# A change to a kernel

A Trainium2 kernel in raw Bass. Each change is traced through the code before it is run; then its result is given, and at the end why.

## The inputs

From the reference program:

~~~python
D_MODEL = 2048
BATCH = 1
SEQ = 256
DEPTH = 1
CHUNK = 64
EPS = 1e-6
GLA_HEADS = 4
GLA_WIDTH = D_MODEL // 2
GLA_DV = GLA_WIDTH // GLA_HEADS
GLA_DK = GLA_DV // 2
GLA_QK = GLA_HEADS * GLA_DK
GLA_GATE_RANK = 16
GLA_TAU = 16.0
MLSTM_HEADS = 4
MLSTM_WIDTH = D_MODEL - GLA_WIDTH
MLSTM_DV = MLSTM_WIDTH // MLSTM_HEADS
MLSTM_DK = MLSTM_DV // 2
MLSTM_QK = MLSTM_HEADS * MLSTM_DK
CONV_WIDTH = 4
IN_SPLITS = (GLA_QK, GLA_QK, GLA_WIDTH, GLA_WIDTH, GLA_GATE_RANK,
             MLSTM_QK, MLSTM_QK, MLSTM_WIDTH, MLSTM_WIDTH, MLSTM_HEADS, MLSTM_HEADS)
IN_COLS = sum(IN_SPLITS)
PEER_HEADS = 8
N_KEYS = 128
N_EXPERTS = N_KEYS * N_KEYS
PEER_QDIM = 256
PEER_TOPK = 16
PEER_BLOCK = 128
PLE_DIM = 256
kernel_name = "hybrid_gla_mlstm_peer_ple"
_drawn_inputs = setup_inputs
def setup_inputs(seed: int = 0) -> dict:
    key = jax.random.key(seed)
    ks = jax.random.split(key, 24)
    f32 = jnp.float32
    def nrm(k, shape, scale):
        return jax.random.normal(k, shape, f32) * scale
    def gain(k, shape):
        return 1.0 + 0.02 * jax.random.normal(k, shape, f32)
    return {
        "x": nrm(ks[0], (BATCH, SEQ, D_MODEL), 1.0),
        "p": nrm(ks[1], (DEPTH, BATCH, SEQ, PLE_DIM), 1.0),
        "norm_mix": gain(ks[2], (DEPTH, D_MODEL)),
        "w_in": nrm(ks[3], (DEPTH, D_MODEL, IN_COLS), D_MODEL ** -0.5),
        "gla_gate_up": nrm(ks[4], (DEPTH, GLA_GATE_RANK, GLA_QK), GLA_GATE_RANK ** -0.5),
        "gla_gate_bias": nrm(ks[5], (DEPTH, GLA_QK), 0.1),
        "gla_norm": gain(ks[6], (DEPTH, GLA_WIDTH)),
        "mlstm_conv_w": nrm(ks[7], (DEPTH, CONV_WIDTH, 2 * MLSTM_QK), CONV_WIDTH ** -0.5),
        "mlstm_conv_b": nrm(ks[8], (DEPTH, 2 * MLSTM_QK), 0.02),
        "mlstm_igate_bias": nrm(ks[9], (DEPTH, MLSTM_HEADS), 0.1),
        "mlstm_fgate_bias": 3.0 + 3.0 * jax.random.uniform(ks[10], (DEPTH, MLSTM_HEADS), f32),
        "mlstm_norm": gain(ks[11], (DEPTH, MLSTM_WIDTH)),
        "w_out": nrm(ks[12], (DEPTH, GLA_WIDTH + MLSTM_WIDTH, D_MODEL), (GLA_WIDTH + MLSTM_WIDTH) ** -0.5),
        "norm_ffn": gain(ks[13], (DEPTH, D_MODEL)),
        "peer_query": nrm(ks[14], (DEPTH, D_MODEL, PEER_HEADS * PEER_QDIM), D_MODEL ** -0.5),
        "peer_sub_keys": nrm(ks[15], (DEPTH, PEER_HEADS, 2, N_KEYS, PEER_QDIM // 2), (PEER_QDIM // 2) ** -0.5),
        "peer_u": nrm(ks[16], (DEPTH, N_EXPERTS, D_MODEL), D_MODEL ** -0.5),
        "peer_v": nrm(ks[17], (DEPTH, N_EXPERTS, D_MODEL), 0.5),
        "norm_ple": gain(ks[18], (DEPTH, D_MODEL)),
        "w_ple": nrm(ks[19], (DEPTH, PLE_DIM, D_MODEL), PLE_DIM ** -0.5),
        "w_ple_gate": nrm(ks[20], (DEPTH, D_MODEL, D_MODEL), D_MODEL ** -0.5),
        "norm_final": gain(ks[21], (D_MODEL,)),
    }
def setup_inputs(seed=0):
    import zlib
    import numpy as np
    out = dict(_drawn_inputs(seed))
    spreads = {}
    factors = {'gla_norm': 24.06,
     'mlstm_conv_b': 3.103,
     'mlstm_igate_bias': 64.0,
     'mlstm_norm': 26.463,
     'norm_ple': 200.0,
     'norm_final': 21.194,
     'norm_ffn': 9.271}
    for name, (base, spread) in spreads.items():
        noise = np.random.default_rng([zlib.crc32(name.encode()), seed]).standard_normal(out[name].shape)
        drawn = base * np.exp(spread * noise) if base else spread * noise
        out[name] = __import__('jax').numpy.asarray(drawn.astype(out[name].dtype))
    for name, factor in factors.items():
        out[name] = (out[name] * factor).astype(out[name].dtype)
    return out
~~~

## The kernel

This version passes the check below. Parts that the changes do not touch are left out, as marked.

~~~python
from contextlib import ExitStack
import concourse.bass as bass
from concourse import mybir
F32 = mybir.dt.float32
F32R = mybir.dt.float32r
BF16 = mybir.dt.bfloat16
I32 = mybir.dt.int32
U32 = mybir.dt.uint32
U8 = mybir.dt.uint8
ALU = mybir.AluOpType
ACT = mybir.ActivationFunctionType
AXX = mybir.AxisListType.X
P = 128
def build(nc, x, p, norm_mix, w_in, gate_up, gate_bias, gla_norm, conv_w, conv_b, ig_bias, fg_bias,
          mlstm_norm, w_out, norm_ffn, peer_query, sub_keys, peer_u, peer_v, norm_ple, w_ple,
          w_ple_gate, norm_final, out):
    _, S, D = x.shape
    NB = S // P
    KT = D // P
    CW = 512
    NQ = 4
    KQ = KT // NQ
# ... lines 23 to 26 left out
    DV = gla_norm.shape[1] // H
# ... lines 28 to 33 left out
    G = NB * PH
    PLE = p.shape[3]
    LEVELS = P.bit_length() - 1
    DEEP = 4
# ... lines 38 to 44 left out
    ND = D // CW
# ... lines 46 to 50 left out
    with ctx:
# ... lines 52 to 70 left out
        raw = next_to("raw", [P, NQ, KQ, CW], F32)
        off_w = used[0]
        w_hi = next_to("w_hi", [P, 2, KQ, CW], F32R)
# ... lines 74 to 78 left out
        ident = next_to("ident", [P, P], F32)
# ... lines 80 to 83 left out
        zero16 = next_to("zero16", [P, CW], BF16)
        diag = next_to("diag", [P, DEEP, P], F32)
        stat = next_to("stat", [P, 64], F32)
        nwt = next_to("nwt", [P, 8], F32)
# ... lines 88 to 97 left out
        tfp = next_to("tfp", [P, 2, KT // 2, P], F32)
# ... lines 99 to 109 left out
        ones = next_to("ones", [P, 1], F32)
# ... lines 111 to 173 left out
        def pair(name):
            return ctx.enter_context(nc.psum_tensor(name, [P, 2 * CW], F32))
        acc = [pair("acc0"), pair("acc1")]
# ... lines 177 to 183 stand in the diff
        hi_first, hi_done, lo_done, slice_used = sem("hi_first"), sem("hi_done"), sem("lo_done"), sem("slice_used")
        acc_free = [sem(f"acc_free{i}") for i in range(2)]
# ... lines 186 to 191 stand in the diff
        smw_hi, smw_lo, sm_ready, smt_ready = sem("smw_hi"), sem("smw_lo"), sem("sm_ready"), sem("smt_ready")
        abs_ready, softp = sem("abs_ready"), sem("softp")
        diff_ready, decay_ready, qk_ready = sem("diff_ready"), sem("decay_ready"), sem("qk_ready")
# ... lines 195 to 219 left out
        u_free, v_free = sem("u_free"), sem("v_free")
# ... lines 221 to 238 left out
        def mix_of(name):
            if name in ("tG2", "tG3"):
                return acc[int(name[-1]) - 2]
            return mix[M[name] % 2]
        def wait_mix(eng, name):
            eng.wait_ge(mix_ready, M[name] + 1)
        def free_sem(name):
            return mix_free[M[name] % 2]
        def take_mix(pe, name):
            m = M[name]
            if m >= n_before_peer and m < n_before_peer + 2:
                pe.wait_ge(peer_taken, 1)
# ... lines 251 to 265 stand in the diff
        last_rows = [(False, 0), (False, 1), (True, 0), (False, 2), (True, 1), (False, 3), (True, 2), (False, 4),
                     (True, 3), (False, 5), (True, 4), (False, 6), (True, 5), (True, 6), (True, 7), (False, 7)]
        L0 = 11
        PH_NO = {"A": 0, "B": 1, "G": 2}
# ... lines 270 to 274 left out
        def tokens_of(phase):
# ... lines 276 to 282 left out
        def query_slice(c, q):
            if c == ND - 1:
                return (qw_t[:, 0], qw_t[:, 1], qw_x[:, :, :], qw_n[:, :, :])[q]
            return (qw_u, qw_v, raw)[c][:, q, :, :]
        first_set = 1 - M["tQ3"] % 2
        first_q, first_sc = mix[first_set][:, 0:2 * P], mix[first_set][:, CW:CW + 2 * NK]
        def q_bank(hh):
            return (mix[1 - first_set] if hh in (2, 3) else acc[0])[:, (hh % 2) * CW:(hh % 2 + 1) * CW]
        def score_bank(hh):
            return acc[1][:, (hh % 2) * CW:(hh % 2 + 1) * CW]
        def qt_of(hh):
            return qt[:, 2 * (hh % 2):2 * (hh % 2) + 2, :]
# ... lines 295 to 306 stand in the diff
                        for q in range(NQ):
                            sp.wait_ge(lo_done, g * NQ + q - NQ + 1)
                            sp.dma_start(raw[:, q, :, :], quarter[q][:, :, col]).then_inc(raw_in[q], 16)
                    with sp.Fori(0, n) as c:
# ... lines 311 to 320 stand in the diff
                sp.dma_start(wsm[:, :, RANK:NSM], wv[:, :, GATES:GATES + 2 * H]).then_inc(wsm_in, 16)
                sp.dma_start(gup[:, :], gate_up[0]).then_inc(gup_in, 16)
                sp.dma_start(gbias[:, 0:1], ig_bias.rearrange("a h -> h a")).then_inc(gb_in, 16)
                sp.dma_start(gbias[:, 1:2], fg_bias.rearrange("a h -> h a")).then_inc(gb_in, 16)
# ... lines 325 to 331 left out
                def query_load(c, q, done):
                    sp.dma_start(query_slice(c, q), quarters[q][:, :, c * CW:(c + 1) * CW]).then_inc(done, 16)
                stream(w_out[0], gB, 2, 0)
                sp.wait_ge(tlo_done, 8)
# ... lines 336 to 338 left out
                for q in range(NQ):
                    sp.wait_ge(lo_done, (gG - 1) * NQ + q + 1)
                    query_load(2, q, q_in[2])
                sp.wait_ge(slice_used, NQ * gG)
                for q in range(NQ):
                    query_load(1, q, q_in[1])
                sp.wait_ge(keyst_ready, 1)
                for q in range(NQ - 1):
                    query_load(3, q, q_in[3])
                sp.wait_ge(xn2_ready, 1)
                query_load(3, NQ - 1, q_in[3])
                sp.wait_ge(q_ready, PH)
                sp.dma_start(nrow[0:1, :], norm_ffn).then_inc(row_in, 16)
                quarter = slices(w_ple_gate[0])
                for q in range(NQ):
                    if q == NQ // 2:
                        sp.wait_ge(v_in[DEEP - 1], 16 * ((TOPK // DEEP) * (G - 1) + len(pe_picks) // DEEP))
                    sp.wait_ge(q_ready, PH)
                    sp.dma_start(raw[:, q, :, :], quarter[q][:, :, 0:CW]).then_inc(raw_in[q], 16)
                stream(w_ple_gate[0], gG + 1, ND - 1, CW)
                for b in range(NB):
                    sp.wait_ge(out_rest[b], 1)
                    sp.dma_start(out[0, b * P:(b + 1) * P, HALF:], hn[:, b, HALF:]).then_inc(out_done, 16)
                    sp.wait_ge(out_ready[b], 1)
                    sp.dma_start(out[0, b * P:(b + 1) * P, 0:HALF], hn[:, b, 0:HALF]).then_inc(out_done, 16)
                sp.wait_ge(out_done, 16 * 2 * NB)
            @block.gpsimd
            def _(pool):
                nc.gpsimd.memset(ident[:, :], 0.0)
# ... lines 368 to 380 stand in the diff
                                        base=0, pattern=[[1, P]], channel_multiplier=-1)
                nc.gpsimd.affine_select(out=sel[:, :, :], in_=sel[:, :, :], compare_op=ALU.not_equal, fill=1.0,
                                        base=0, pattern=[[-1, H], [0, P]], channel_multiplier=1)
                pool.drain().then_inc(const_ready, 1)
                pool.wait_ge(tlo_done, 8)
# ... lines 386 to 389 left out
                nc.gpsimd.tensor_copy(i16[:, :], ti[:, 0, :]).then_inc(const_ready, 1)
# ... lines 391 to 394 left out
                def step(g, e, up, down, lead=0):
# ... lines 396 to 408 left out
                    for i in range(TOPK + lead):
                        if up and i < TOPK:
                            k = i
                            pool.wait_ge(u_free, g * TOPK + k + 1)
# ... lines 413 to 416 left out
                        if down and i >= lead:
                            k = i - lead
                            pool.wait_ge(v_free, (g - 1) * TOPK + k + 1)
# ... lines 420 to 423 left out
                def row_u(g, e, k):
                    pool.wait_ge(u_free, g * TOPK + k + 1)
# ... lines 426 to 428 left out
                def row_v(g, e, k):
                    pool.wait_ge(v_free, g * TOPK + k + 1)
# ... lines 431 to 484 left out
                for for_pe, j in last_rows:
                    k = (pe_picks if for_pe else dve_picks)[j]
                    if for_pe:
                        pool.wait_ge(v_free, (G - 1) * TOPK + j + 1)
                    elif j < DEEP:
                        pool.wait_ge(u_free, G * TOPK + j + 1)
# ... lines 491 to 500 left out
            def _(act):
                def rms_square(src, junk, phase_no, b):
                    act.activation(junk, src, ACT.Square, accum_out=stat[:, 2 * phase_no + b:2 * phase_no + b + 1]).then_inc(ssq_ready, 1)
                def rms_sqrt(n, lo, hi):
                    act.wait_ge(var_ready, n)
                    act.activation(stat[:, 16 + lo:16 + hi], stat[:, 8 + lo:8 + hi], ACT.Sqrt).then_inc(sqrt_ready, 1)
                def t_hi_part(phase, items=range(4)):
                    no = PH_NO[phase]
                    for i in items:
                        act.wait_ge(tf_ready, 4 * no + i + 1)
                        act.activation(part(tokens_of(phase)[0], phase, i), staged(phase, i), ACT.Copy).then_inc(thi_done, 1)
                def split_hi(s):
                    g, q = s // NQ, s % NQ
                    act.wait_ge(raw_in[q], 16 * (g + 1))
# ... lines 515 to 518 left out
                    act.activation(high_of(s), raw[:, q, :, :], ACT.Copy).then_inc(hi_done, 1)
                def copy_out(g, dst, func):
                    act.wait_ge(slice_used, NQ * (g + 1))
                    for b in range(NB):
                        ins = act.activation(dst[:, b, :], acc_view(g)[:, b, :], func, scale=stat[:, 16 + b:17 + b])
                    ins.then_inc(acc_free[g % 2], 1)
                def acc_view(g):
# ... lines 526 to 532 stand in the diff
                rows(pF, norm_ffn.rearrange("a (k p) -> (a k) p", p=P), KT)
# ... lines 534 to 548 stand in the diff
                        act.wait_ge(abs_ready, n + 1)
                        act.activation(e, e, ACT.Exp, scale=-1.0)
                    act.drain()
                    for e, lnv in pieces:
                        act.activation(lnv, e, ACT.Ln, bias=1.0).then_inc(softp, 1)
                dests = {4: (gv[:, :, 0:CW], ACT.Copy), 5: (gv[:, :, CW:2 * CW], ACT.Copy),
                         6: (mv[:, :, 0:CW], ACT.Copy), 7: (mv[:, :, CW:2 * CW], ACT.Copy),
                         8: (y[:, :, 0:CW], ACT.Silu), 9: (y[:, :, CW:2 * CW], ACT.Silu),
                         10: (y[:, :, W2:W2 + CW], ACT.Sigmoid), 11: (y[:, :, W2 + CW:2 * W2], ACT.Sigmoid)}
                def put_out(g):
                    if g == 4:
                        act.wait_ge(src_ready, NB)
# ... lines 561 to 579 left out
                def head_sqrt(no, col):
                    act.wait_ge(hvar_ready, no)
                    act.activation(stat[:, col:col + 8], stat[:, col:col + 8], ACT.Sqrt).then_inc(hsqrt_ready, 1)
# ... lines 583 to 589 left out
                def act_slot(s):
                    if s == 2:
                        rms_square(h[:, 0, :], y[:, 0, :], 0, 0)
                        act.wait_ge(wsm_in, 32)
                        act.activation(wsm_hl[:, :, 0:NSM], wsm[:, :, :], ACT.Copy).then_inc(smw_hi, 1)
# ... lines 595 to 601 left out
                    if s in (18, 19):
                        act.drain()
                        act.wait_ge(const_ready, 1)
# ... lines 605 to 625 left out
                    if s == 47:
                        t_hi_part("B", (0, 1))
                for g in range(NA):
# ... lines 629 to 634 stand in the diff
                split_hi(NQ * gB)
                put_out(NA - 1)
                split_hi(NQ * gB + 1)
                t_hi_part("B", (2, 3))
# ... lines 639 to 649 left out
                def take_first_query():
                    act.wait_ge(q_first, 1)
                    act.activation(qt_of(0)[:, :, 0:P], first_q.rearrange("p (a t) -> p a t", t=P), ACT.Copy).then_inc(qt_first, 1)
                def take_second_query():
                    act.wait_ge(q_second, 1)
                    act.activation(qt_of(1)[:, :, 0:P], q_bank(1).rearrange("p (a t) -> p a t", t=S)[:, :, 0:P],
                                   ACT.Copy).then_inc(qt_second, 1)
# ... lines 657 to 660 left out
                def take_query(hh):
# ... lines 662 to 664 left out
                    first = P if hh < 2 else 0
                    act.activation(qt_of(hh)[:, :, first:], q_bank(hh).rearrange("p (a t) -> p a t", t=S)[:, :, first:],
                                   ACT.Copy).then_inc(qt_ready, 1)
# ... lines 668 to 676 left out
                def gelu_of(g):
                    act.wait_ge(u_free, DEEP + TOPK * (g + 1))
                    act.activation(act_a[:, :], dots[:, :], ACT.Gelu_apprx_tanh).then_inc(gelu_ready, 1)
                def first_gelu():
                    act.wait_ge(u_free, DEEP + FIRST)
                    act.activation(act_a[:, 0:FIRST], dots[:, 0:FIRST], ACT.Gelu_apprx_tanh).then_inc(gelu_half, 1)
                def other_gelu():
                    act.wait_ge(u_free, DEEP + TOPK)
                    act.activation(act_a[:, FIRST:], dots[:, FIRST:], ACT.Gelu_apprx_tanh).then_inc(gelu_ready, 1)
                def first_diags(picks):
# ... lines 687 to 690 left out
                    for k in picks:
                        act.wait_ge(v_free, k + 1)
                        act.activation(diag[:, k % DEEP, :], ident[:, :], ACT.Copy, scale=wgt[:, k:k + 1]).then_inc(diag_ready, 1)
                def diags(g, picks=range(TOPK)):
                    if picks[0] == 0:
                        act.wait_ge(w_ready, g + 1)
                    for k in picks:
                        act.wait_ge(v_free, g * TOPK + k + 1)
                        act.activation(diag[:, k % DEEP, :], ident[:, :], ACT.Copy, scale=wgt[:, k:k + 1]).then_inc(diag_ready, 1)
                def take_ple(c):
                    wait_mix(act, f"pl{c}")
                    act.activation(ple_tile(c), mix_of(f"pl{c}")[:, :].rearrange("p (b n) -> p b n", b=NB), ACT.Copy).then_inc(free_sem(f"pl{c}"), 1)
# ... lines 703 to 748 left out
                for j, k in enumerate(pe_picks):
# ... lines 750 to 753 left out
                    act.wait_ge(v_free, (G - 1) * TOPK + j + 1)
                    act.activation(diag[:, j % DEEP, :], ident[:, :], ACT.Copy, scale=wgt[:, k:k + 1]).then_inc(diag_ready, 1)
                act.wait_ge(v_free, DEEP + (G - 1) * TOPK + 6)
# ... lines 757 to 768 left out
                for g in range(gG, gG + ND):
                    for q in range(NQ):
                        if g * NQ + q >= NQ * gG + 3:
                            split_hi(g * NQ + q)
                        if (g, q) == (gG, 2):
                            act.wait_ge(h_ready, 2 * NB)
                            act.wait_ge(tlo_done, 12)
# ... lines 776 to 786 left out
                for b in range(NB):
# ... lines 788 to 795 left out
                    act.activation(hn[:, b, HALF:], hn[:, b, HALF:], ACT.Copy, scale=stat[:, 22 + b:23 + b]).then_inc(out_rest[b], 1)
            @block.vector
            def _(dve):
                V = nc.vector
                def rms_scale(n, ssq_count, lo, hi):
                    dve.wait_ge(ssq_ready, ssq_count)
                    v, r, t = stat[:, 8 + lo:8 + hi], stat[:, 16 + lo:16 + hi], nwt[:, 0:hi - lo]
                    V.tensor_scalar(v, stat[:, lo:hi], 1.0 / D, EPS, ALU.mult, ALU.add).then_inc(var_ready, 1)
# ... lines 804 to 816 left out
                def t_scale(phase, gain, i):
                    name = f"t{phase}{i}"
                    dve.drain()
# ... lines 820 to 826 stand in the diff
                    dve.drain().then_inc(w_done, 1)
                def t_lo_part(phase, i):
                    dve.wait_ge(thi_done, 4 * PH_NO[phase] + i + 1)
                    hi, lo = tokens_of(phase)
                    V.tensor_tensor(part(lo, phase, i), staged(phase, i), part(hi, phase, i).bitcast(F32),
                                    ALU.subtract).then_inc(tlo_done, 1)
                def split_lo(s):
                    q = s % NQ
                    dve.wait_ge(hi_done, s + 1)
                    if s >= NQ * gG + 3:
                        dve.wait_ge(slice_used, s - 2)
                    elif 2 <= s < NQ * gG:
# ... lines 839 to 859 stand in the diff
                def small_steps(i):
                    m = mix_of(("sm", "smt", "z")[i])
                    wait_mix(dve, ("sm", "smt", "z")[i])
# ... lines 863 to 905 left out
                def differences(lv):
                    if lv >= 2:
                        dve.wait_ge(mix_ready, M[f"lv{lv - 2}"] + 1)
# ... lines 909 to 920 left out
                def take_level(name, lv):
                    wait_mix(dve, name)
                    if name == f"lv{LEVELS}":
                        V.tensor_copy(stx[:, :, :], mix_of(name)[:, 0:H * P].rearrange("p (h t) -> p h t", t=P)).then_inc(free_sem(name), 1)
                        return
                    V.copy_predicated(st[:, :, :, :].rearrange("p b h t -> p (b h) t"),
                                      mask[:, lv, :].unsqueeze(1).to_broadcast([P, NB * H, P]),
                                      mix_of(name)[:, :].rearrange("p (n t) -> p n t", t=P)).then_inc(free_sem(name), 1)
# ... lines 929 to 955 left out
                def copy_heads(name, dst):
                    b = int(name[-1])
                    wait_mix(dve, name)
                    V.tensor_copy(dst[:, b, :], mix_of(name)[:, :]).then_inc(free_sem(name), 1)
# ... lines 960 to 966 left out
                def token_scales():
                    rms_scale(1, 2, 0, 2)
                    for b in range(NB):
                        V.tensor_scalar(diag[:, b, :], ident[:, :], stat[:, 16 + b:17 + b], None, ALU.mult).then_inc(src_ready, 1)
# ... lines 971 to 976 left out
                def dve_slot(s):
# ... lines 978 to 981 left out
                    if s == 4:
                        wait_mix(dve, "rsb")
                        V.tensor_copy(rs_row, mix_of("rsb")[:, 0:S]).then_inc(free_sem("rsb"), 1)
# ... lines 985 to 1006 left out
                    if s == L0 + 3:
                        wait_mix(dve, "cols")
                        V.tensor_copy(stat[:, 40:56], mix_of("cols")[:, 0:16]).then_inc(free_sem("cols"), 1)
# ... lines 1010 to 1023 left out
                    if s == 35:
# ... lines 1025 to 1027 left out
                        V.scalar_tensor_tensor(sv, mix_of("ps")[:, :], KSC, sv, ALU.mult, ALU.mult).then_inc(free_sem("ps"), 1)
                        wait_mix(dve, "psx")
                        sv = stx2[:, :, :].rearrange("p h t -> p (h t)")
                        V.scalar_tensor_tensor(sv, mix_of("psx")[:, 0:H * P], KSC, sv, ALU.mult, ALU.mult).then_inc(free_sem("psx"), 1)
# ... lines 1032 to 1034 left out
                    if s == 37:
                        dn = small[:, 16:24]
                        wait_mix(dve, "den")
                        V.tensor_copy(dn, mix_of("den")[:, 0:8]).then_inc(free_sem("den"), 1)
# ... lines 1039 to 1110 left out
                cols = slice((ND - 1) * CW, D)
# ... lines 1112 to 1181 left out
                def products(g, b, picks=range(TOPK), select=None):
                    for k in picks:
                        dve.wait_ge(u_in[k % DEEP], 16 * (TOPK // DEEP) * g + 16 * (k // DEEP + 1))
                        V.tensor_tensor_reduce(out=u_ring[:, k % DEEP, :], in0=u_ring[:, k % DEEP, :], in1=xn2[:, b, :],
                                               scale=1.0, scalar=0.0, op0=ALU.mult, op1=ALU.add,
                                               accum_out=dots[:, k:k + 1]).then_inc(u_free, 1)
# ... lines 1188 to 1195 left out
                def first_product(k):
# ... lines 1197 to 1201 left out
                    ins.then_inc(u_free, 1)
# ... lines 1203 to 1214 left out
                dve.wait_ge(const_ready, 2)
# ... lines 1216 to 1250 left out
                def add_half(b, pairs, i):
# ... lines 1252 to 1257 left out
                    dve.drain().then_inc(src_ready, 1)
# ... lines 1259 to 1266 left out
                def normed_last():
                    for i in range(2):
                        cols = slice(i * 2 * CW, (i + 1) * 2 * CW)
# ... lines 1270 to 1292 left out
                V.tensor_copy(pt[:, :, :], mix_of("pt")[:, 0:2 * S].rearrange("p (k t) -> p k t", t=S)).then_inc(free_sem("pt"), 1)
# ... lines 1294 to 1330 left out
                def gain_of(c):
                    cols = slice(c * CW, (c + 1) * CW)
# ... lines 1333 to 1354 left out
                cols = slice((ND - 1) * CW, D)
                for b in range(NB):
# ... lines 1357 to 1369 left out
                    V.tensor_scalar(v, stat[:, 6 + b:7 + b], 1.0 / D, EPS, ALU.mult, ALU.add).then_inc(var_ready, 1)
                    V.tensor_tensor(hn[:, b, cols], h[:, b, cols], nrow[:, cols], ALU.mult)
# ... lines 1372 to 1376 left out
            def _(pe):
                T = nc.tensor
                def transposes(phase, items=range(4)):
# ... lines 1380 to 1390 stand in the diff
                            kt = kh * 8 + k
                            o = mix_of(name)[:, k * P:(k + 1) * P]
                            ins = T.transpose(o, src[:, b, kt * P:(kt + 1) * P], ident[:, :])
                        ins.then_inc(mix_ready, 1)
# ... lines 1395 to 1397 left out
                def token_slice(q, lo_count, blocks=range(NB), ks=range(KQ)):
                    hi, lo = tokens_of("G" if lo_count > NQ * gG else "B")
                    w_high, w_low = high_of(lo_count - 1), low_of(lo_count - 1)
                    into = acc_of((lo_count - 1) // NQ)
                    pe.wait_ge(lo_done, lo_count)
                    for k in ks:
                        kt = q * KQ + k
                        for b in blocks:
                            tok = slice(b * P, (b + 1) * P)
                            for n, (a, w) in enumerate(((hi, w_high), (hi, w_low), (lo, w_high))):
                                ins = T.matmul(into[:, b * CW:(b + 1) * CW], a[:, kt, tok], w[:, k, :],
                                               start=(kt == 0 and n == 0), stop=(kt == KT - 1 and n == 2))
                    if blocks[-1] == NB - 1:
# ... lines 1411 to 1425 stand in the diff
                            kt = q * KQ + k
                            if n == 0 and q == 0 and k == KQ // 2:
                                pe.wait_ge(hi_done, 1)
                            for c in range(CW // P):
                                ins = T.matmul(acc[0][:, c * S:(c + 1) * S], w[:, q, k, c * P:(c + 1) * P], a[:, kt, :],
                                               start=(kt == 0 and n == 0 and c % 2 == 0), stop=False, skip_group_check=True)
                    ins.then_inc(slice_used, 1)
                def column_slice(q, lo_count):
                    if lo_count <= 2:
# ... lines 1435 to 1443 stand in the diff
                            kt = q * KQ + k
                            for c in range(CW // P):
                                ins = T.matmul(acc[set_no][:, c * S:(c + 1) * S], w[:, s_slot, k, c * P:(c + 1) * P], a[:, kt, :],
                                               start=(kt == 0 and n == 0 and c % 2 == 0), stop=(kt == KT - 1 and n == 2),
                                               skip_group_check=True)
                    ins.then_inc(slice_used, 1)
                def out_slice(q, lo_count):
                    w_high, w_low, into = high_of(lo_count - 1), low_of(lo_count - 1), acc_of((lo_count - 1) // NQ)
                    pe.wait_ge(hi_done, lo_count)
                    for n, (a, w) in enumerate(((t_hi, w_high), (t_lo, w_high), (t_hi, w_low))):
                        if n == 1 and lo_count == NQ * gB + 3:
                            pe.wait_ge(tlo_done, 8)
                        if n == 2:
                            pe.wait_ge(lo_done, lo_count)
                        for k in range(KQ):
                            kt = q * KQ + k
                            for b in range(NB):
                                ins = T.matmul(into[:, b * CW:(b + 1) * CW], a[:, kt, b * P:(b + 1) * P], w[:, k, :],
                                               start=(kt == 0 and n == 0), stop=(kt == KT - 1 and n == 2))
                    ins.then_inc(slice_used, 1)
                def chunk(g, kind, after=None):
                    begin_chunk(g % 2, g // 2 if g >= 2 else None)
                    for q in range(NQ):
# ... lines 1467 to 1480 stand in the diff
                        ins = T.matmul(m[0:NSM, 0:S], wsm_hl[:, kt, 0:NSM], t_lo[:, kt, :], start=False, stop=(kt == KT - 1), skip_group_check=True)
                    ins.then_inc(mix_ready, 1)
                def level_item(name, lv):
                    take_mix(pe, name)
                    m = mix_of(name)
# ... lines 1486 to 1499 left out
                    ins.then_inc(mix_ready, 1)
                def attend(name, within, across, values):
                    b = int(name[-1])
                    take_mix(pe, name)
                    for n in range(H):
                        o, cols = mix_of(name)[:, n * DV:(n + 1) * DV], slice(n * DV, (n + 1) * DV)
                        ins = T.matmul(o, within[:, b, n, :], values[:, b, cols], start=True, stop=(b == 0))
                        if b == 1:
# ... lines 1508 to 1520 stand in the diff
                        small_products()
                    if s == 4:
                        take_mix(pe, "smt")
                        pe.wait_ge(sm_ready, 1)
                        m = mix_of("smt")
                        T.matmul(m[0:RANK, 0:S], sm_sum[:, 0:RANK], small_t, start=True, stop=True)
                        T.matmul(m[0:H, S:2 * S], sm_sum[:, RANK:RANK + H], small_t, start=True, stop=True)
                        T.matmul(m[0:H, 2 * S:3 * S], sm_sum[:, RANK + H:NSM], small_t, start=True, stop=True).then_inc(mix_ready, 1)
                    if s == 6:
# ... lines 1530 to 1534 left out
                        ins.then_inc(mix_ready, 1)
                    if s == L0:
                        level_item("lvd", LEVELS)
                    if s == L0 + 1:
# ... lines 1539 to 1544 left out
                        ins.then_inc(mix_ready, 1)
# ... lines 1546 to 1548 left out
                        ins.then_inc(mix_ready, 1)
# ... lines 1550 to 1557 left out
                    if s == 33:
# ... lines 1559 to 1564 left out
                        ins.then_inc(mix_ready, 1)
# ... lines 1566 to 1568 left out
                        ins.then_inc(mix_ready, 1)
                    if s == 35:
# ... lines 1571 to 1578 left out
                        ins.then_inc(mix_ready, 1)
# ... lines 1580 to 1587 left out
                pe.wait_ge(tlo_done, 6)
                def transpose_h(c):
# ... lines 1590 to 1595 left out
                    ins.then_inc(mix_ready, 1)
                def after_b(s):
# ... lines 1598 to 1600 left out
                    if r == 1:
                        pe.wait_ge(thi_done, 8)
                    if r in (5, 9, 13):
                        transpose_h(r // 4 - 1)
                    if r == 7:
                        for i in range(2):
# ... lines 1607 to 1610 left out
                            ins.then_inc(mix_ready, 1)
# ... lines 1612 to 1672 left out
                last_transposes(1).then_inc(mix_ready, 1)
# ... lines 1674 to 1679 left out
                query(1, range(0, KQ), (1,)).then_inc(u_slot_read, 1)
# ... lines 1681 to 1684 left out
                for q in range(NQ):
# ... lines 1686 to 1693 left out
                    query(3, range(KQ * q, KQ * q + KQ)).then_inc(v_slot_read if q < NQ - 1 else q_ready, 1)
# ... lines 1695 to 1816 left out
~~~

## The check

Each version is built for the chip and then run in the instruction-level simulator with its race detector on. The run must end, and the outputs must be finite and agree with the reference within bounds. A version can fail by a data race, a semaphore race, a deadlock, NaN or inf, wrong values, a read of memory that it has not written, or a refusal by the build. The simulator fills memory that was never written with NaN and refuses most reads of bytes that still belong to an earlier tile.

## Change 1, to the kernel above

~~~diff
--- before.py
+++ after.py
@@ -177,7 +177,7 @@
         mix = [pair("mix0"), pair("mix1")]
         def sem(name):
             return ctx.enter_context(nc.semaphore(name))
-        x_in = [sem(f"x_in{b}") for b in range(NB)]
+        x_in = [sem(f"x_in{q}") for q in range(NQ)]
         par_first, par_in, wsm_in, gup_in, gb_in = sem("par_first"), sem("par_in"), sem("wsm_in"), sem("gup_in"), sem("gb_in")
         keys_in, nffn_in, nfin_in, p_in, wple_in = (sem(n) for n in ("keys_in", "nffn_in", "nfin_in", "p_in", "wple_in"))
         raw_in = [sem(f"raw_in{q}") for q in range(NQ)]
@@ -186,6 +186,7 @@
         mix_ready = sem("mix_ready")
         mix_free = [sem(f"mix_free{i}") for i in range(2)]
         const_ready, mask_ready = sem("const_ready"), sem("mask_ready")
+        ident_ready, zero_ready = sem("ident_ready"), sem("zero_ready")
         tf_ready, thi_done, tlo_done = sem("tf_ready"), sem("thi_done"), sem("tlo_done")
         ssq_ready, var_ready, sqrt_ready = sem("ssq_ready"), sem("var_ready"), sem("sqrt_ready")
         src_ready = sem("src_ready")
@@ -251,15 +252,19 @@
             elif m >= 2:
                 pe.wait_ge(mix_free[m % 2], m // 2)
         def item(phase, i):
-            return (i % 2, i // 2) if phase in "AB" else (i // 2, i % 2)
+            return (i % 2, i // 2) if phase == "B" else (i // 2, i % 2)
         small_t = y[0:2 * NSM, 0, 0:S]
         ones_pp, rs_row = stx[:, 0, :], stx[:, 1:3, :].rearrange("p b t -> p (b t)")
         def src_blocks(phase):
             return {"A": h, "B": y, "G": h}[phase]
         def part(t, phase, i):
+            if phase == "A":
+                return t[:, 4 * i:4 * i + 4, :]
             b, kh = item(phase, i)
             return t[:, kh * 8:kh * 8 + 8, b * P:(b + 1) * P]
         def staged(phase, i):
+            if phase == "A":
+                return tfp[:, i % 2, :, :].rearrange("p (k b) t -> p k (b t)", b=NB)
             return t_q[:, 4 * i:4 * i + 4, :] if phase == "Q" else (tfp_gate if phase == "G" else tfp)[:, i % 2, :, :]
         dve_picks = range(1, TOPK, 2)
         pe_picks = range(0, TOPK, 2)
@@ -295,12 +300,11 @@
         with nc.Block() as block:
             @block.sync
             def _(sp):
-                HD = D // 2
-                def tokens_in(kh):
-                    for b in range(NB):
-                        sp.dma_start(h[:, b, kh * HD:(kh + 1) * HD],
-                                     x[0, b * P:(b + 1) * P, kh * HD:(kh + 1) * HD]).then_inc(x_in[b], 16)
-                tokens_in(0)
+                def tokens_in(q, blocks=range(NB)):
+                    cols = slice(q * CW, (q + 1) * CW)
+                    for b in blocks:
+                        sp.dma_start(h[:, b, cols], x[0, b * P:(b + 1) * P, cols]).then_inc(x_in[q], 16)
+                tokens_in(0, (0,))
                 def stream(w, g0, n, col0):
                     quarter = slices(w)
                     def chunk(g, col):
@@ -311,10 +315,10 @@
                         chunk(c + g0, bass.ds(c * CW + col0, CW))
                 quarter = slices(w_in[0])
                 for q in range(NQ):
+                    if q in (1, 2):
+                        tokens_in(q)
                     if q == 2:
-                        for b in range(NB):
-                            sp.wait_ge(x_in[b], 16)
-                        tokens_in(1)
+                        tokens_in(3)
                     sp.dma_start(raw[:, q, :, :], quarter[q][:, :, 0:CW]).then_inc(raw_in[q], 16)
                 wv = w_in[0].rearrange("(k p) n -> p k n", p=P)
                 sp.dma_start(wsm[:, :, 0:RANK], wv[:, :, GLR:GLR + RANK]).then_inc(wsm_in, 16)
@@ -368,13 +372,13 @@
                 pool.drain()
                 nc.gpsimd.affine_select(out=ident[:, :], in_=ident[:, :], compare_op=ALU.not_equal, fill=1.0,
                                         base=0, pattern=[[-1, P]], channel_multiplier=1)
+                pool.drain().then_inc(ident_ready, 1)
                 nc.gpsimd.iota(it_i[:, :], pattern=[[1, P]], base=0, channel_multiplier=0)
                 nc.gpsimd.iota(it_p[:, :], pattern=[[0, P]], base=0, channel_multiplier=1)
                 nc.gpsimd.memset(cbias[:, :], 0.0)
                 nc.gpsimd.memset(sel[:, :, :], 0.0)
                 nc.gpsimd.memset(ones[:, :], 1.0)
                 nc.gpsimd.memset(ones_pp, 1.0)
-                nc.gpsimd.memset(zero16[:, :], 0.0)
                 nc.gpsimd.memset(cin[:, :, 0:CONV - 1], 0.0)
                 pool.drain()
                 nc.gpsimd.affine_select(out=cbias[:, :], in_=cbias[:, :], compare_op=ALU.is_ge, fill=BIG,
@@ -526,7 +530,10 @@
                     return acc_of(g)[:, :].rearrange("p (b n) -> p b n", n=CW)
                 def rows(dst0, vec, n, done=par_in):
                     act.dma_start(stack[dst0:dst0 + n, :], vec).then_inc(done, 16)
+                act.dma_start(h[:, 1, 0:CW], x[0, P:2 * P, 0:CW]).then_inc(x_in[0], 16)
                 rows(pM, norm_mix.rearrange("a (k p) -> (a k) p", p=P), KT, par_first)
+                act.wait_ge(ident_ready, 1)
+                act.activation(nwt[:, 7:8], ident[:, 0:1], ACT.Sqrt)
                 rows(pG, gla_norm.rearrange("a (k p) -> (a k) p", p=P), KT // 2)
                 rows(pG + KT // 2, mlstm_norm.rearrange("a (k p) -> (a k) p", p=P), KT // 2)
                 rows(pP, norm_ple.rearrange("a (k p) -> (a k) p", p=P), KT)
@@ -534,15 +541,11 @@
                 rows(pB, gate_bias.rearrange("a (k p) -> (a k) p", p=P), 4)
                 rows(pC, conv_w.rearrange("a t (k p) -> (a t k) p", p=P), 8 * CONV)
                 rows(pCB, conv_b.rearrange("a (k p) -> (a k) p", p=P), 8)
-                act.wait_ge(const_ready, 1)
-                act.activation(nwt[:, 7:8], ones[:, :], ACT.Sqrt)
                 t_hi_part("A", (0,))
                 act.wait_ge(raw_in[0], 16)
-                act.activation(w_hi[:, 0, 0:KQ // 2, :], raw[:, 0, 0:KQ // 2, :], ACT.Copy).then_inc(hi_first, 1)
-                t_hi_part("A", (1,))
                 act.activation(w_hi[:, 0, KQ // 2:, :], raw[:, 0, KQ // 2:, :], ACT.Copy).then_inc(hi_done, 1)
                 split_hi(1)
-                t_hi_part("A", (2, 3))
+                t_hi_part("A", (1,))
                 def softplus_parts():
                     pieces = ((tfp[:, 0, :, :], tfp[:, 1, :, :]), (rowm[0:H, 2, :], rowm[0:H, 3, :]))
                     for n, (e, _) in enumerate(pieces):
@@ -629,6 +632,8 @@
                     for q in range(NQ):
                         if g * NQ + q >= 2:
                             split_hi(g * NQ + q)
+                        if g * NQ + q == 2:
+                            t_hi_part("A", (2, 3))
                         if q == 1 and g >= 5:
                             put_out(g - 1)
                         act_slot(g * NQ + q)
@@ -820,7 +825,7 @@
                     wait_mix(dve, name)
                     dst = staged(phase, i)
                     n, w = dst.shape[1], dst.shape[2]
-                    first = gain + (4 * i if phase == "Q" else 8 * item(phase, i)[1])
+                    first = gain + (4 * i if phase in "AQ" else 8 * item(phase, i)[1])
                     w_done = tq_ready if phase == "Q" else tf_ready
                     V.tensor_tensor(dst, mix_of(name)[:, :].rearrange("p (k t) -> p k t", t=w),
                                     par[:, first:first + n].unsqueeze(2).to_broadcast([P, n, w]), ALU.mult).then_inc(free_sem(name), 1)
@@ -839,21 +844,25 @@
                         dve.wait_ge(slice_used, s - 1)
                     V.tensor_tensor(low_of(s), raw[:, q, :, :], high_of(s).bitcast(F32),
                                     ALU.subtract).then_inc(lo_done, 1)
-                dve.wait_ge(const_ready, 1)
-                dve.drain().then_inc(u_free, DEEP)
-                dve.drain().then_inc(v_free, DEEP)
+                V.memset(zero16[:, :], 0.0).then_inc(zero_ready, 1)
                 wait_mix(dve, "par")
                 V.tensor_copy(par[:, pM:pM + KT], mix_of("par")[:, 0:KT]).then_inc(free_sem("par"), 1)
                 t_scale("A", pM, 0)
+                dve.wait_ge(raw_in[0], 16)
+                V.tensor_copy(w_hi[:, 0, 0:KQ // 2, :], raw[:, 0, 0:KQ // 2, :]).then_inc(hi_first, 1)
+                t_lo_part("A", 0)
+                dve.drain()
+                split_lo(0)
                 t_scale("A", pM, 1)
-                t_lo_part("A", 0)
                 t_lo_part("A", 1)
-                split_lo(0)
                 split_lo(1)
                 t_scale("A", pM, 2)
                 t_scale("A", pM, 3)
                 t_lo_part("A", 2)
                 t_lo_part("A", 3)
+                dve.wait_ge(const_ready, 1)
+                dve.drain().then_inc(u_free, DEEP)
+                dve.drain().then_inc(v_free, DEEP)
                 wait_mix(dve, "parx")
                 V.tensor_copy(par[:, KT:], mix_of("parx")[:, KT:NPAR]).then_inc(free_sem("parx"), 1)
                 V.tensor_tensor(sm_sum[:, :], ident[0:2 * NSM, 0:NSM], ident[0:2 * NSM, NSM:2 * NSM], ALU.add)
@@ -1380,11 +1389,17 @@
                     src = src_blocks(phase)
                     for i in items:
                         name = f"t{phase}{i}"
+                        if phase == "A":
+                            pe.wait_ge(x_in[i], 16 * NB)
+                            take_mix(pe, name)
+                            for k in range(4):
+                                for b in range(NB):
+                                    ins = T.transpose(mix_of(name)[:, (k * NB + b) * P:(k * NB + b + 1) * P],
+                                                      src[:, b, (4 * i + k) * P:(4 * i + k + 1) * P], ident[:, :])
+                            ins.then_inc(mix_ready, 1)
+                            continue
                         b, kh = item(phase, i)
-                        if phase == "A":
-                            pe.wait_ge(x_in[b], 16 * (kh + 1))
-                        else:
-                            pe.wait_ge(src_ready, {"B": NB + kh, "G": 2 * NB + 2 * b + kh}[phase] + 1)
+                        pe.wait_ge(src_ready, {"B": NB + kh, "G": 2 * NB + 2 * b + kh}[phase] + 1)
                         if name not in ("tG2", "tG3"):
                             take_mix(pe, name)
                         for k in range(8):
@@ -1411,15 +1426,17 @@
                         ins.then_inc(slice_used, 1)
                     return ins
                 def first_column_slice(q):
+                    pe.wait_ge(thi_done, q + 1)
                     if q == 0:
                         pe.wait_ge(hi_first, 1)
                     else:
                         pe.wait_ge(hi_done, q + 1)
                     for n, (w, a) in enumerate(((w_hi, t_hi), (w_hi, t_lo), (w_lo, t_hi))):
-                        if n == 2 and q == 0:
-                            transposes("A", (2, 3))
-                        if n == 1 and q == 0:
-                            pe.wait_ge(tlo_done, 2)
+                        if n == 1:
+                            transposes("A", (q + 1,))
+                            pe.wait_ge(tlo_done, q + 1)
+                        if n == 2 and q == 1:
+                            transposes("A", (3,))
                         if n == 2:
                             pe.wait_ge(lo_done, q + 1)
                         for k in range(KQ):
@@ -1435,9 +1452,11 @@
                         return first_column_slice(q)
                     set_no, s_slot = (lo_count - 1) // NQ % 2, q % 2
                     pe.wait_ge(hi_done, lo_count)
+                    if lo_count <= NQ:
+                        pe.wait_ge(thi_done, lo_count)
                     for n, (w, a) in enumerate(((w_hi, t_hi), (w_hi, t_lo), (w_lo, t_hi))):
-                        if n == 1 and lo_count == NQ - 1:
-                            pe.wait_ge(tlo_done, 4)
+                        if n == 1 and lo_count <= NQ:
+                            pe.wait_ge(tlo_done, lo_count)
                         if n == 2:
                             pe.wait_ge(lo_done, lo_count)
                         for k in range(KQ):
@@ -1467,14 +1486,21 @@
                         kind(q, g * NQ + q + 1)
                         if after is not None:
                             after(g * NQ + q)
-                pe.wait_ge(const_ready, 1)
+                def warm(n):
+                    for _ in range(n):
+                        T.matmul(acc[1][:, 0:CW], zero16[:, 0:P], zero16[:, :], start=True, stop=True, skip_group_check=True)
+                pe.wait_ge(zero_ready, 1)
+                warm(6)
+                pe.wait_ge(ident_ready, 1)
                 pe.wait_ge(par_first, 16)
                 T.transpose(mix_of("par")[:, 0:KT], stack[0:KT, :], ident[0:KT, 0:KT]).then_inc(mix_ready, 1)
-                transposes("A", (0, 1))
-                pe.wait_ge(thi_done, 2)
+                transposes("A", (0,))
+                warm(5)
                 def small_products():
                     take_mix(pe, "sm")
                     pe.wait_ge(smw_lo, 1)
+                    pe.wait_ge(thi_done, 4)
+                    pe.wait_ge(tlo_done, 4)
                     m = mix_of("sm")
                     for kt in range(KT):
                         T.matmul(m[0:2 * NSM, 0:S], wsm_hl[:, kt, :], t_hi[:, kt, :], start=(kt == 0), stop=False, skip_group_check=True)
@@ -1508,13 +1534,12 @@
                             ins = T.matmul(o, across[:, n, :], values[:, 0, cols], start=False, stop=True)
                     ins.then_inc(mix_ready, 1)
                 def pe_slot(s):
-                    if s == 0:
+                    if s == 1:
                         take_mix(pe, "parx")
                         pe.wait_ge(par_in, 16 * 7)
                         T.transpose(mix_of("parx")[:, 0:NPAR], stack[:, :], ident[0:NPAR, 0:NPAR]).then_inc(mix_ready, 1)
-                    if s == 1:
-                        pe.wait_ge(thi_done, 4)
                     if s == 2:
+                        pe.wait_ge(const_ready, 1)
                         take_mix(pe, "rsb")
                         pe.wait_ge(src_ready, NB)
                         T.matmul(mix_of("rsb")[:, 0:S], ones_pp, diag[:, 0:NB, :], start=True, stop=True).then_inc(mix_ready, 1)
~~~

### Trace

1. The hunks, in order.
 - `x_in` becomes NQ=4 semaphores, one per 512-column group.
 - `ident_ready` and `zero_ready` are new.
 - `item`, `part` and `staged` give phase A a new layout: k-tiles 4i..4i+3, both token blocks.
 - SP loads `h` by column group, and its `x_in` wait goes.
 - Pool signals `ident_ready` and drops the `zero16` memset.
 - ACT loads block 1 of group 0, takes its dummy Sqrt from `ident`, loses its `const_ready` wait and its first-half `w_hi` copy, and does tA2/tA3 after `split_hi(2)`.
 - `t_scale` changes its gain index.
 - DVE memsets `zero16`, copies the first half of `w_hi`, is reordered, and waits on `const_ready` later.
 - PE changes `transposes`, the column slices, the warm matmuls into `acc[1]`, `small_products`, and slots 0 to 2.

2. Do the `x_in` counts meet `pe.wait_ge(x_in[i], 16 * NB)` = 32? Group 0 gets 16 from SP's `tokens_in(0, (0,))` and 16 from ACT's DMA of `h[:, 1, 0:CW]`. Groups 1, 2 and 3 each get two SP DMAs, before raw quarters 1, 2 and 2. The Trainium skill's DMA page warns that two DMAs sharing a semaphore can meet an intermediate wait out of order. The only printed wait is for the total of 32, and no third DMA increments any of the four. The removed SP waits for 16 separated reuse of one semaphore; there is no such reuse now.

3. Does the layout agree end to end? For i=2, k=1, b=1, the transpose reads `src[:, 1, 9*128:10*128]`, which lies in columns 1024..1535 of `x_in[2]`, and writes mix columns (1*2+1)*128 = 384..511. `t_scale` views the mix as [P,4,256], so this is k=1, t=128..255. The gain index is `gain + 4*2`, plus k, so 9. `staged` is `tfp[:, 0]`, 8x128 regrouped to 4x256 contiguous. `part` is `t_hi[:, 8:12, :]`, so kt=9, tokens 128..255. All agree, and the last item (i=3) ends at kt=15 and column 2047. Eight transposes of 128 fill the 1024-column pair, none crossing a bank.

4. Is the mix order kept? Before: par, tA0, tA1, tA2, tA3, parx. After: par and tA0 at the start, tA1 in slice 0, tA2 and tA3 in slice 1, parx at slot 1, rsb at slot 2. The order is the same, so each `M` still names its own increment of `mix_ready`. With m=0..5, tA1 waits `mix_free[0]`>=1 (par copied), tA2 `mix_free[1]`>=1 (tA0), tA3 `mix_free[0]`>=2 (tA1), and parx `mix_free[1]`>=2 (tA2).

5. Could the engines deadlock?
 - PE: warm, par, tA0, warm, then slice 0 waits `thi_done` 1, `hi_first` 1 and `hi_done` 1.
 - DVE: memset, par, t_scale 0, first-half copy, then t_lo 0 on `thi_done` 1. ACT gives that after `tf_ready` 1, then gives `hi_done` 1 from raw quarter 0.
 - PE issues tA1 at n=1 and needs `tlo_done` 1, then `lo_done` 1. DVE does both before waiting on tA1.
 - Slice 1 needs `thi_done` 2 and `hi_done` 2. ACT does `split_hi(1)` and then t_hi 1, after `tf_ready` 2 from tA1.
 - DVE does t_lo 1 and `split_lo(1)`, giving `tlo_done` 2 and `lo_done` 2. PE has issued tA2 before waiting on the first and tA3 before waiting on the second.
 - DVE then scales 2 and 3, and waits `thi_done` 3. ACT reaches that after `split_hi(2)`, whose printed wait is on raw quarter 2; its other lines are left out, but slices 0 and 1 do not depend on it.
 - The parx wait on DVE comes after t_scale 2 freed mix[1]. Slice 2 needs `thi_done` 3, `tlo_done` 3 and `hi_done` 3, all upstream. No cycle appears.

6. Is `tfp` overwritten early? t_scale 2 rewrites `tfp[:, 0]`. DVE has already run t_lo 0, whose wait on `thi_done` 1 shows ACT's read ended, and `t_scale` opens with `dve.drain()`. t_scale 3 follows t_lo 1 with `thi_done` 2 in the same way.

7. `w_hi[:, 0]` now has two writers, in disjoint halves. Readers: PE waits `hi_first` for k=0,1 and `hi_done` 1 at k=KQ//2=2. DVE's `split_lo(0)` reads both halves; its own write is covered by the `dve.drain()` just before, ACT's by `hi_done` 1. The VectorE page says pipeline order alone does not make a same-engine read-after-write safe, so that drain carries the case. The raw read follows `dve.wait_ge(raw_in[0], 16)`. An F32 to F32R copy on DVE suits SBUF operands, and the low part subtracts what was stored.

8. Does each slice read only finished tokens? Slice q uses kt=4q..4q+3, which is exactly part q. n=0 follows `thi_done` q+1, n=1 follows `tlo_done` q+1, for q=0 to 3. `small_products` reads all sixteen and waits for 4 of each. Later chunks come after these on PE.

9. Do the warm matmuls disturb anything? They read `zero16` after `zero_ready`; DVE's memset writes all 512 columns. They write one bank of `acc[1]`, which nothing printed reads before chunk 1. There c=0 starts with `start=True`, which clears the 2 KiB bank's bits, and c=1 then overwrites with bits clear, as the PSUM page describes. MATMULs run in program order, so the zeros cannot land late.

10. The moved `const_ready` waits. PE before slot 2 uses `ident` (after `ident_ready`), `stack` and `zero16`; `ones_pp` is first read at slot 2, after its new wait. DVE reads `ident` for `sm_sum` after its wait. ACT's dummy Sqrt reads column 0 of `ident` (one 1, the rest 0), finite, after `ident_ready`. ACT's `rms_square` on `h` comes after `tf_ready` 4, which derives from all four `x_in` waits. Whether pool's scratch, such as `it_i`, shares bytes with a buffer now written earlier stands in left-out allocation lines and cannot be decided here.

11. Weighing: the riskiest new access is DVE's read of its own half of `w_hi` in `split_lo(0)`, closed by the added `dve.drain()`. Counts, order and layout agree throughout. The residual risk is an alias or an `x_in` use in left-out lines. The forecast is a pass.

Verdict before the run: it passes the check (chance of passing: 82 in 100).

### Result

The version passed the check. It also gave the right result on a Trainium2 chip.

## Why change 1 passed

A near version deadlocked:

~~~text
DeadlockException: Deadlock detected!
simulate(): machine quiescent with 14 timeline(s) still parked — deadlock:
  Core 0: DVE waits for PE, PE waits for ACT, ACT waits for DVE.
  The program has branches, so an instruction said to be still to come may never run.
  Core 0: DVE is stuck at I-3049 (TensorTensor, kernel.py:830): mix_ready (Sem124) is 3 and must be >= 4. PE I-4991 (Matmult, kernel.py:1540) would add 1, but comes 1 instruction after I-4990, where PE is stuck; 43 more instructions would add to it.
[cut]
~~~

From that version to this one:

~~~diff
--- before.py
+++ after.py
@@ -1535,5 +1535,5 @@
                     ins.then_inc(mix_ready, 1)
                 def pe_slot(s):
-                    if s == 0:
+                    if s == 1:
                         take_mix(pe, "parx")
                         pe.wait_ge(par_in, 16 * 7)
~~~

The easiest break is the place of `parx` in the alternation of `mix`. `take_mix` waits for `mix_free[m % 2]` to reach `m // 2`, with `m` from a fixed order, so PE must issue items in that order. The change moves `transposes("A", ...)` into the slices: tA1 in slice 0, tA2 and tA3 in slice 1. `if s == 1:` puts `parx` after tA3, as its number 5 needs.

The near version has `if s == 0:`, so `parx` comes after tA1. By then `mix_ready` is 3: par, tA0, tA1. `parx` needs `mix_free[1]` at 2. tA0 gave the first; tA2 would give the second, from DVE, but PE issues tA2 only after `parx`. DVE sits in `t_scale` at I-3049, needing `mix_ready` 4, the message's numbers. I-4991, at line 1540, is the `parx` transpose by the line numbers of the diff. I-4990, just before it, is then its `take_mix` wait: the other wait, on `par_in`, is met by seven `rows` DMAs that ACT issues at its start. The cut message names no semaphore for PE. "ACT waits for DVE" is likely `tf_ready` 3 for tA2. "PE waits for ACT" fits less directly: ACT also increments `mix_free` in `take_ple`, but the increment next due is DVE's.

The deciding rule comes from the code: slot order must match `M`.

The trace in hindsight. Step 4 decided it: it put `parx` after tA3 and derived `mix_free[1]`>=2 from tA2, the wait that the near version cannot meet; step 5 then ran the slices without a cycle. Step 10 left possible sharing of bytes by pool scratch to left-out lines, and step 5 relied on left-out lines of `split_hi` for `split_hi(2)`. The simulator pass settles both for the simulated run, and the chip run gave the right result. That `pe_slot` runs after its slice rests on `after(g * NQ + q)`; the call that passes it is left out.

To carry over. When transposes that share two alternating PSUM tiles move into later slices, recheck that every other user of those tiles is still issued in its numbered place, and compute which increment its `mix_free` wait needs.
